# A change to a kernel

A Trainium2 kernel in Tile for eight cores. Each change is traced through the code before it is run; then its result is given, and at the end why.

## The inputs

From the reference program:

~~~python
D_MODEL = 2048
BATCH = 1
SEQ = 256
DEPTH = 1
GDN_HEADS = 16
GDN_HEAD_K = 128
GDN_HEAD_V = 128
GDN_CONV = 4
GDN_CHUNK = 64
QK_W = GDN_HEADS * GDN_HEAD_K
V_W = GDN_HEADS * GDN_HEAD_V
SC_WIDTH = 2048
SC_CONV = 3
D_FF = -(-8 * D_MODEL // (3 * 256)) * 256
EPS = 1e-6
IN_SIZES = (QK_W, QK_W, V_W, V_W, GDN_HEADS, GDN_HEADS, SC_WIDTH, SC_WIDTH, SC_WIDTH, D_MODEL, D_MODEL)
IN_WIDTH = sum(IN_SIZES)
kernel_name = "hybrid_gdn_shortconv_gated_merge"
_drawn_inputs = setup_float32
def setup_float32(seed: int = 0) -> dict:
    key = jax.random.key(0)
    ks = jax.random.split(key, 17)
    L = DEPTH
    nrm = lambda k, shape, fan_in: jax.random.normal(k, shape, jnp.float32) * (fan_in ** -0.5)
    gain = lambda k, shape: 1.0 + 0.02 * jax.random.normal(k, shape, jnp.float32)
    return {
        "x": jax.random.normal(ks[0], (BATCH, SEQ, D_MODEL), jnp.float32),
        "ln_mix_g": gain(ks[1], (L, D_MODEL)),
        "w_in": nrm(ks[2], (L, D_MODEL, IN_WIDTH), D_MODEL),
        "conv_qkv_w": nrm(ks[3], (L, GDN_CONV, 2 * QK_W + V_W), GDN_CONV),
        "A_log": jnp.log(jax.random.uniform(ks[4], (L, GDN_HEADS), jnp.float32, 1.0, 16.0)),
        "dt_bias": 0.1 * jax.random.normal(ks[5], (L, GDN_HEADS), jnp.float32),
        "gdn_norm_g": gain(ks[6], (L, GDN_HEAD_V)),
        "w_proj_a": nrm(ks[7], (L, V_W, D_MODEL), V_W),
        "conv_sc_w": nrm(ks[8], (L, SC_CONV, SC_WIDTH), SC_CONV),
        "w_proj_b": nrm(ks[9], (L, SC_WIDTH, D_MODEL), SC_WIDTH),
        "w_out": nrm(ks[10], (L, D_MODEL, D_MODEL), D_MODEL),
        "ln_ffn_g": gain(ks[11], (L, D_MODEL)),
        "w_gate": nrm(ks[12], (L, D_MODEL, D_FF), D_MODEL),
        "w_up": nrm(ks[13], (L, D_MODEL, D_FF), D_MODEL),
        "w_down": nrm(ks[14], (L, D_FF, D_MODEL), D_FF),
        "ln_final_g": gain(ks[15], (D_MODEL,)),
    }
def setup_float32(seed=0):
    import zlib
    import numpy as np
    out = dict(_drawn_inputs(seed))
    spreads = {}
    factors = {'dt_bias': 8.0, 'gdn_norm_g': 8.0, 'ln_ffn_g': 4.446, 'ln_final_g': 2.748}
    for name, (base, spread) in spreads.items():
        noise = np.random.default_rng([zlib.crc32(name.encode()), seed]).standard_normal(out[name].shape)
        drawn = base * np.exp(spread * noise) if base else spread * noise
        out[name] = __import__('jax').numpy.asarray(drawn.astype(out[name].dtype))
    for name, factor in factors.items():
        out[name] = (out[name] * factor).astype(out[name].dtype)
    return out
def setup_inputs():
    return {k: jnp.asarray(v).astype(jnp.bfloat16) for k, v in setup_float32(0).items()}
~~~

## The kernel

This version passes the check below. Parts that the changes do not touch are left out, as marked.

~~~python
import numpy as np
import ml_dtypes
import concourse.bass as bass
from concourse import mybir
AX = ("core_a", "core_b", "hbm")
BF = mybir.dt.bfloat16
F32 = mybir.dt.float32
AF = mybir.ActivationFunctionType
OP = mybir.AluOpType
AXX = mybir.AxisListType.X
D = 2048
KT = 16
EPS = 1e-6
GROUPS = [list(range(8))]
def input_shard_spec():
    col = (None, None, AX)
    return {
        "w_proj_a": col,
        "w_proj_b": col,
        "w_out": col,
        "w_gate": col,
        "w_up": col,
# ... lines 23 to 29 left out
def _consts():
    i = np.arange(128)
    cols = []
    cols.append((i[:, None] <= i[None, :]) * 1.0)
    low = lambda m: -1.0 * (
        (i[:, None] // (2 * m) == i[None, :] // (2 * m))
        & ((i[:, None] // m) % 2 == 1)
        & ((i[None, :] // m) % 2 == 0)
    )
    cols.append(low(1).T)
    for m in (2, 4, 8, 16, 32, 64):
        cols.append(low(m).reshape(128, 64 // m, 2, m)[:, :, 0, :].reshape(128, 64))
    return np.concatenate(cols, axis=1).astype(ml_dtypes.bfloat16)
def kernel(tc, ins, outs):
    nc = tc.nc
    out = outs[0]
    V, A, G, PE, SP = nc.vector, nc.scalar, nc.gpsimd, nc.tensor, nc.sync
    x = ins["x"][0]
    w_in = ins["w_in"][0]
    wa, wb, wo = ins["w_proj_a"][0], ins["w_proj_b"][0], ins["w_out"][0]
    wg, wu, wd = ins["w_gate"][0], ins["w_up"][0], ins["w_down"][0]
    cdram = nc.inline_tensor(_consts(), name="gdn_consts")
    import contextlib
    es = contextlib.ExitStack()
    with es, nc.allow_non_contiguous_dma(reason="small parameter loads"), nc.allow_low_precision(reason="bf16 operands"):
        per = es.enter_context(tc.sbuf_pool(name="per", bufs=1))
        wpool = es.enter_context(tc.sbuf_pool(name="w8", bufs=6))
        def P(shape, dt, name):
            return per.tile(shape, dt, name=name)
        wgu = P([128, KT, 1408], BF, "wgu")
        ex = [P([128, 8, 2, 128], BF, f"ex{i}") for i in range(6)]
        ob_all, oa_all, mg_all = ex[0:2], ex[2:4], ex[4:6]
        h_all = [P([128, 8, 256], BF, f"h_all{h}") for h in range(2)]
        s_all = [P([128, 8, 1 + h // 3 * 2], F32, f"s_all{h}") for h in range(4)]
        cst = P([128, 640], BF, "cst")
        idn = P([128, 2, 128], BF, "idn")
        negm_t = P([128, 128], F32, "negm")
        ident, ones, utri, negm, nm1T = idn[:, 0], idn[:, 1], cst[:, 0:128], negm_t[:], cst[:, 128:256]
        nmask = {m: cst[:, 256 + 64 * k:320 + 64 * k] for k, m in enumerate((2, 4, 8, 16, 32, 64))}
        xT_own = P([128, 2, 256], BF, "xT_own")
        vec = P([128, 49], F32, "vec")
        gmix, cw, csc, ng, gffn = vec[:, 0:16], vec[:, 16:40], vec[:, 40:46], vec[:, 46:47], vec[:, 47:49]
        gfin = P([128, 256], BF, "gfin")
        hT = [P([128, 2, 128], BF, f"hT{h}") for h in range(2)]
        tga = P([128, 2, 256], F32, "tga")
        tgb = P([128, 2, 256], F32, "tgb")
        hpay = [P([128, 256], BF, f"hpay{h}") for h in range(2)]
        mpay = [P([128, 2, 128], BF, f"mpay{h}") for h in range(2)]
        rbc = [P([128, 128], F32, f"rbc{h}") for h in range(2)]
        mhalf = P([128, 4], F32, "mhalf")
        phalf = P([128, 2, 2], F32, "phalf")
        warm = P([128, 128], BF, "warm")
        V.memset(warm[:], 0.0)
        G.memset(ident, 0.0)
        G.affine_select(out=ident, in_=ident, compare_op=OP.not_equal, fill=1.0, base=0, pattern=[[-1, 128]], channel_multiplier=1)
        V.memset(ones, 1.0)
        V.memset(mhalf[:], -0.5)
        V.memset(phalf[:], 0.5)
        stA = es.enter_context(contextlib.ExitStack())
        ccA = stA.enter_context(tc.collective(
            replica_groups=GROUPS,
            shared_outs=[t[:] for t in (*ex, *h_all, *s_all)],
            sems=16))
        semA = iter(ccA.sems)
        def rsqrt(dst, src, eps, scale=1.0):
            V.tensor_scalar(dst, src, scale, eps, OP.mult, OP.add)
            return G.tensor_tensor(dst, dst, mhalf[:, 0:dst.shape[1]], op=OP.pow)
        def dep(later, earlier, cls):
            tc.add_manual_dep(later.ins, earlier.ins.name,
                              mybir.DependencyInfo(cls, mybir.DependencyReason.DATA), reason="kernel order")
        def after(later, earlier):
            dep(later, earlier, mybir.DependencyClass.NoSync)
        stream = []
        def wdma(dst, src, ahead=5):
            i = SP.dma_start(out=dst, in_=src)
            if len(stream) >= ahead:
                dep(i, stream[-ahead], mybir.DependencyClass.Sync)
            if stream:
                after(i, stream[-1])
            stream.append(i)
            if 3 <= len(stream) < 9:
                dst, src = small.pop(0)
                after(SP.dma_start(out=dst, in_=src), i)
            return i
        def rms(dst, src):
            flat = src[:].rearrange("p r c -> p (r c)")
            i = V.tensor_scalar(flat, flat, 1.0, EPS, OP.mult, OP.add, accum_out=dst[:])
            G.tensor_tensor(dst[:], dst[:], mhalf[:, 0:1], op=OP.pow)
            return i
        def allgather(cc, sem, dst, src, pat):
            inc = cc.remote_dma_broadcast_einops(dst, src, remote_sem=sem, repeat=pat)
            cc.wait_inc(sem, inc, acquire=[dst])
        def send_part(cc, sem, dst, src, pat):
            return cc.remote_dma_broadcast_einops(dst, src, remote_sem=sem, repeat=pat)
        with contextlib.ExitStack() as early:
            ep = early.enter_context(tc.sbuf_pool(name="early", bufs=1))
            def E(shape, dt, name, tag=None):
                if tag:
                    return ep.tile(shape, dt, name=name, tag=tag, bufs=1)
                return ep.tile(shape, dt, name=name)
            def T2(shape, name):
                return ep.tile(shape, F32, name=name, tag="f2", bufs=4)
            def T1(shape, name):
                return ep.tile(shape, BF, name=name, tag="b1", bufs=3)
            xt = wpool.tile([128, 2, D], BF, name="xt", tag="w8")
            xnT = E([128, KT, 256], BF, "xnT")
            wab = E([128, KT, 32], BF, "wab")
            def load_x(eng, c):
                sl = slice(c * 512, (c + 1) * 512)
                return eng.dma_start(out=xt[:, :, sl], in_=x[:, sl].rearrange("(a p) f -> p a f", p=128))
            xi = [load_x(SP, c) for c in range(3)]
            for c in range(2):
                after(xi[c + 1], xi[c])
            vrowA = E([16, 128], BF, "vrowA")
            vrowB = E([9, 128], BF, "vrowB")
            cvr = E([4, 3, 256], BF, "cvr")
            alog = E([128, 2], BF, "alog")
            dtb = E([128, 2], BF, "dtb")
            A.dma_start(out=vrowA[:], in_=ins["ln_mix_g"][0].rearrange("(k p) -> k p", p=128))
            pid = nc.partition_id()
            small = [
                (cvr[:], ins["conv_qkv_w"][0].rearrange("t (s e) -> t s e", s=3)[:, :, bass.ds(pid * 256, 256)]),
                (vrowB[0:6, :], ins["conv_sc_w"][0].rearrange("t (h c) -> (t h) c", h=2)),
                (vrowB[6:7, :], ins["gdn_norm_g"][:, :]),
                (vrowB[7:9, :], ins["ln_ffn_g"][0].rearrange("(h c) -> h c", h=2)),
                (alog[:], ins["A_log"][0].partition_broadcast(128)),
                (dtb[:], ins["dt_bias"][0].partition_broadcast(128)),
            ]
            levels = (2, 4, 8, 16, 32, 64)
            Zn = {(m, a): E([128, 2, 128], BF, f"Zn{m}_{a}") for m in levels for a in range(2)}
            for m in levels:
                for a in range(2):
                    zero = G.memset(Zn[m, a][:], 0.0)
            def load_sq(src, name):
                t = wpool.tile([128, KT, 256], BF, name=name, tag="w8")
                for qd in range(4):
                    wdma(t[:, qd * 4:(qd + 1) * 4, :], src[qd * 512:(qd + 1) * 512, :].rearrange("(k p) c -> p k c", p=128))
                return t
            def load_in(off, name):
                return load_sq(w_in[:, bass.ds(pid * 256 + off, 256)], name)
            w_k = wpool.tile([128, KT, 256], BF, name="w_k", tag="w8")
            for qd in range(4):
                wdma(w_k[:, qd * 4:(qd + 1) * 4, :], w_in[qd * 512:(qd + 1) * 512, bass.ds(pid * 256 + 2048, 256)].rearrange("(k p) c -> p k c", p=128))
                if qd == 0:
                    after(stream[0], xi[2])
                if qd == 1:
                    after(load_x(SP, 3), stream[1])
            w_v = load_in(4096, "w_v")
            wdma(wab[:], w_in[:, 8192:8224].rearrange("(k p) c -> p k c", p=128))
            w_q = load_in(0, "w_q")
            wdma(cst[:], cdram[:, :])
            w_z = load_in(6144, "w_z")
            after(SP.dma_start(out=gfin[:], in_=ins["ln_final_g"][:].partition_broadcast(128)), stream[-1])
            w_ga = load_in(14368, "w_ga")
            w_c = load_in(8224 + 2048, "w_c")
            w_h = load_in(8224 + 4096, "w_h")
            w_b = load_in(8224, "w_b")
            w_gb = load_in(14368 + 2048, "w_gb")
            w_pa = load_sq(wa, "w_pa")
            w_pb = load_sq(wb, "w_pb")
            w_o = load_sq(wo, "w_o")
            wgu_parts = [(o, src, c0, wdt, k, kp)
                         for o, src, c0, wdt, kp in ((896, wg, 0, 256, 4), (1152, wu, 0, 256, 4), (0, wg, 256, 448, 2), (448, wu, 256, 448, 2))
                         for k in range(0, KT, kp)]
            def load_wgu(n, hold=None, ahead=3):
                for o, src, c0, wdt, k, kp in wgu_parts[:n]:
                    i = wdma(wgu[:, k:k + kp, o:o + wdt],
                             src[k * 128:(k + kp) * 128, c0:c0 + wdt].rearrange("(k p) c -> p k c", p=128), ahead)
                    if hold is not None:
                        dep(i, hold, mybir.DependencyClass.Sync)
                        hold = None
                del wgu_parts[:n]
            load_wgu(5)
            ps1 = early.enter_context(tc.psum_pool(name="psA", bufs=1))
            def proj_ps(name):
                return ps1.tile([128, 2, 256], F32, name=name, tag="proj", bufs=3)
            def big_ps(name, shape=(128, 4, 128), dt=F32):
                return ps1.tile(list(shape), dt, name=name, tag="big", bufs=3)
            def inv_ps(name, a, shape, dt=F32):
                return ps1.tile(list(shape), dt, name=name, tag=f"inv{a}", bufs=1)
            tsl = lambda a: slice(a * 128, (a + 1) * 128)
            A.preload_act_table_set("natural_log_exp_and_others")
            wps = proj_ps("wps")
            for i in range(21):
                PE.matmul(wps[:, 0, 0:128], warm[:], warm[:], start=True, stop=True)
            evacs, evacs_a = [], []
            seq = []
            def in_order(i):
                if seq:
                    after(i, seq[-1])
                seq[:] = [i]
                return i
            def transpose_x(c):
                for j in range(2):
                    if not j:
                        tp = big_ps("tpx", (128, 2, 256), BF)
                    elif c < 3:
                        tp = inv_ps("tpx", c % 2, (128, 2, 256), BF)
                    else:
                        tp = ps1.tile([128, 2, 256], BF, name="tpx", tag="proj", bufs=3)
                    k0 = c * 4 + j * 2
                    for k in range(2):
                        for a in range(2):
                            in_order(PE.transpose(tp[:, k, tsl(a)], xt[:, a, (k0 + k) * 128:(k0 + k + 1) * 128], ident))
                    if c == j == 0:
                        gps0 = big_ps("gps0", (128, 16), BF)
                        in_order(PE.transpose(gps0[:], vrowA[:], ident[0:16, 0:16]))
                        V.tensor_copy(gmix, gps0[:])
                    if j == 0:
                        evacs.append(V.tensor_tensor(xnT[:, k0:k0 + 2, :], tp[:], gmix[:, k0:k0 + 2].unsqueeze(2).to_broadcast([128, 2, 256]), OP.mult))
                    else:
                        for k in range(2):
                            ev_a = A.activation(xnT[:, k0 + k, :], tp[:, k, :], AF.Copy, scale=gmix[:, k0 + k:k0 + k + 1])
                        evacs_a.append(ev_a)
            kps = [proj_ps(f"kps{ct}")[:, 0, :] for ct in range(2)]
            def project_k(c):
                for k in range(4 * c, 4 * c + 4):
                    for ct in range(2):
                        in_order(PE.matmul(kps[ct], w_k[:, k, ct * 128:(ct + 1) * 128], xnT[:, k, :], start=(k == 0), stop=(k == KT - 1)))
            for c in range(3):
                transpose_x(c)
            project_k(0)
            project_k(1)
            transpose_x(3)
            xop = inv_ps("xop", 0, (128, 2, 256), BF)
            for ct in range(2):
                for a in range(2):
                    in_order(PE.transpose(xop[:, ct, tsl(a)], xt[:, a, bass.ds(pid * 256 + ct * 128, 128)], ident))
            project_k(2)
            project_k(3)
            ss = E([128, 2, 4], F32, "ss")
            rs = E([128, 2], F32, "rs")
            junkA = T1([128, 512], "junkA")
            junkV = T1([128, 512], "junkV")
            for c in range(4):
                sl = slice(c * 512, (c + 1) * 512)
                i = V.scalar_tensor_tensor(junkV[:], xt[:, 0, sl], 1.0, xt[:, 0, sl], OP.mult, OP.mult, accum_out=ss[:, 0, c:c + 1])
                ia = A.activation(junkA[:], xt[:, 1, sl], AF.Square, accum_out=ss[:, 1, c:c + 1])
                if c:
                    after(i, evacs[max(c, 2)])
                    after(ia, evacs_a[max(c, 2)])
            V.reduce_sum(rs[:], ss[:], axis=AXX)
            after(rsqrt(rs[:], rs[:], EPS, 1.0 / D), zero)
            after(A.activation(xT_own[:], xop[:], AF.Copy), ia)
            rb = E([128, 256], F32, "rb")
            rb2 = E([128, 256], F32, "rb2")
            def row_broadcast(dst, src, n):
                dgf = T2([128, n, 128], "dgf")
                dg = T1([128, 2, n, 128], "dg")
                for i in range(n):
                    V.tensor_scalar(dgf[:, i, :], ident, src[:, i:i + 1], None, OP.mult)
                V.tensor_copy(dg[:, 0], dgf[:])
                V.tensor_tensor(dg[:, 1], dgf[:], dg[:, 0], OP.subtract)
                rp = big_ps("rp", (128, n * 128))
                for i in range(2):
                    mm = PE.matmul(rp[:], ones, dg[:, i].rearrange("p n t -> p (n t)"), start=(i == 0), stop=(i == 1))
                A.activation(dst, rp[:], AF.Copy)
                return mm
            vps2 = [proj_ps("vps0")[:, 0, :]]
            def project_v(ct, k0=0, k1=KT):
                for k in range(k0, k1):
                    in_order(PE.matmul(vps2[ct], w_v[:, k, ct * 128:(ct + 1) * 128], xnT[:, k, :], start=(k == 0), stop=(k == KT - 1)))
            project_v(0, 0, 8)
            pst = big_ps("pst", (128, 40), BF)
            for s in range(3):
                for h in range(2):
                    i = s * 2 + h
                    in_order(PE.transpose(pst[:, i * 4:i * 4 + 4], cvr[:, s, h * 128:(h + 1) * 128], ident[0:4, 0:4]))
            in_order(PE.transpose(pst[:, 24:33], vrowB[:], ident[0:9, 0:9]))
            project_v(0, 8, 16)
            in_order(row_broadcast(rb[:], rs, 2))
            V.tensor_copy(vec[:, 16:49], pst[:, 0:33])
            V.tensor_scalar(ng, ng, float(np.sqrt(128.0)), None, OP.mult)
            gffn2 = E([128, 2], F32, "gffn2")
            V.tensor_scalar(gffn2[:], gffn, 0.5, None, OP.mult)
            A.activation(rb2[:], rb[:], AF.Square)
            rbb = rb[:].unsqueeze(1).to_broadcast([128, 2, 256])
            last_mm, mms = [], []
            def proj(w, name):
                ps = proj_ps(name)
                mms.clear()
                for ct in range(2):
                    for k in range(KT):
                        i = PE.matmul(ps[:, ct, :], w[:, k, ct * 128:(ct + 1) * 128], xnT[:, k, :], start=(k == 0), stop=(k == KT - 1))
                        mms.append(i)
                last_mm[:] = [i]
                return ps
            vps2.append(big_ps("vps1", (128, 256))[:])
            project_v(1)
            abps = big_ps("abps", (128, 2, 32))
            for a in range(2):
                for k in range(KT):
                    PE.matmul(abps[:, a, :], xnT[:, k, tsl(a)], wab[:, k, :], start=(k == 0), stop=(k == KT - 1))
            ab = E([128, 2, 2, 2], F32, "ab")
            abv = abps[:].rearrange("p a (j e) -> p a j e", j=2)[:, :, :, bass.ds(pid * 2, 2)]
            for a in range(2):
                V.tensor_scalar(ab[:, a], abv[:, a], rs[:, a:a + 1], None, OP.mult)
            b_, a_ = ab[:, :, 0, :], ab[:, :, 1, :]
            beta = E([128, 2, 2], F32, "beta")
            e0 = A.activation(beta[:], b_, AF.Exp, scale=-1.0)
            nega = E([128, 2], F32, "nega")
            after(A.activation(nega[:], alog[:], AF.Exp), e0)
# ... lines 332 to 334 left out
            y = E([128, 2, 2], F32, "y")
            V.tensor_tensor(y[:], a_, dtb[:].unsqueeze(1).to_broadcast([128, 2, 2]), OP.add)
            sp = E([128, 2, 2], F32, "sp")
            A.activation(sp[:], y[:], AF.Abs)
            A.activation(sp[:], sp[:], AF.Exp, scale=-1.0)
            A.activation(sp[:], sp[:], AF.Ln, bias=1.0)
            V.scalar_tensor_tensor(sp[:], y[:], 0.0, sp[:], OP.max, OP.add)
            gg = E([128, 2, 2], F32, "gg")
            V.tensor_tensor(gg[:], sp[:], nega[:].unsqueeze(1).to_broadcast([128, 2, 2]), OP.mult)
            ghi = E([128, 2, 2], BF, "ghi")
            glo = E([128, 2, 2], BF, "glo")
            V.tensor_copy(ghi[:], gg[:])
            split = V.tensor_tensor(glo[:], gg[:], ghi[:], OP.subtract)
            gbc = ep.tile([128, 2, 4, 128], BF, name="gbc", tag="f2", bufs=4)
            G.tensor_copy(gbc[:, 0], ghi[:].rearrange("p a h -> p (a h)").unsqueeze(2).to_broadcast([128, 4, 128]))
            G.tensor_copy(gbc[:, 1], glo[:].rearrange("p a h -> p (a h)").unsqueeze(2).to_broadcast([128, 4, 128]))
            gps = big_ps("gps", (128, 3, 2))
            for a in range(2):
                PE.matmul(gps[:, a, :], utri, ghi[:, a, :], start=True, stop=False)
                PE.matmul(gps[:, a, :], utri, glo[:, a, :], start=False, stop=True)
            PE.matmul(gps[:, 2, :], ones, ghi[:, 0, :], start=True, stop=False)
            PE.matmul(gps[:, 2, :], ones, glo[:, 0, :], start=False, stop=True)
            Gc = E([128, 3, 2], F32, "Gc")
            V.tensor_copy(Gc[:], gps[:])
            grow = big_ps("grow")
            for u in range(4):
                PE.matmul(grow[:, u, :], gbc[:, 0, u, :], utri, start=True, stop=False)
                PE.matmul(grow[:, u, :], gbc[:, 1, u, :], utri, start=False, stop=True)
            DT = E([128, 4, 128], F32, "DT")
            after(V.tensor_scalar(negm, utri, 1e30, -1e30, OP.mult, OP.add), split)
# ... lines 365 to 378 left out
            def evac_pre(ps, name):
                pre = ep.tile([128, 2, 259], BF, name=name + "_pre", tag="pre", bufs=3)
                G.memset(pre[:, :, 0:3], 0.0)
                for h in range(2):
                    V.tensor_tensor(pre[:, h, 3:], ps[h], rb[:], OP.mult)
                return pre
            def conv_silu(pre, s, name):
                acc = T2([128, 2, 256], name + "_acc")
                r = E([128, 2, 256], BF, name)
                for h in range(2):
                    c0 = (s * 2 + h) * 4
                    if s == 1:
                        V.tensor_scalar(acc[:, h, :], pre[:, h, 0:256], cw[:, c0:c0 + 1], None, OP.mult)
                    else:
                        A.activation(acc[:, h, :], pre[:, h, 0:256], AF.Copy, scale=cw[:, c0:c0 + 1])
                    for t in range(1, 4):
                        V.scalar_tensor_tensor(acc[:, h, :], pre[:, h, t:t + 256], cw[:, c0 + t:c0 + t + 1], acc[:, h, :], OP.mult, OP.add)
                    after(A.activation(r[:, h, :], acc[:, h, :], AF.Silu), tbl)
                return r
            kpre = evac_pre(kps, "k")
            vpre = evac_pre(vps2, "v")
            kT = conv_silu(kpre, 1, "kT")
            ksq = T1([128, 2, 256], "ksq")
            for h in range(2):
                A.activation(ksq[:, h, :], kT[:, h, :], AF.Square)
            KK = big_ps("KK")
            for h in range(2):
                for a in range(2):
                    PE.matmul(KK[:, a * 2 + h, :], kT[:, h, tsl(a)], kT[:, h, tsl(a)], start=True, stop=True)
            kss = big_ps("kss", (128, 2, 2))
            for u in range(4):
                a, h = u // 2, u % 2
                PE.matmul(kss[:, a, h:h + 1], ksq[:, h, tsl(a)], ones[:, 0:1], start=True, stop=True)
            nk2 = E([128, 2, 2], F32, "nk2")
            V.tensor_scalar(nk2[:], kss[:], EPS, None, OP.add)
            snk = E([128, 2, 2], F32, "snk")
            G.tensor_tensor(snk[:], nk2[:], phalf[:], op=OP.pow)
# ... lines 416 to 418 left out
            AT = E([128, 4, 128], BF, "AT", "s3")
            XX = [E([128, 2, 2, 128], BF, f"XX{a}", f"s{4 + a}") for a in range(2)]
            def bc2(m):
                return m.unsqueeze(1).to_broadcast([128, 2, 128])
            for a in range(2):
                for h in range(2):
                    u = a * 2 + h
                    V.scalar_tensor_tensor(AT[:, u, :], KK[:, u, :], c1[:, a, h:h + 1], DT[:, u, :], OP.mult, OP.mult)
                t1 = T1([128, 2, 128], f"t1_{a}")
                V.tensor_tensor(t1[:], AT[:, 2 * a:2 * a + 2, :], bc2(nm1T), OP.mult)
                V.tensor_tensor(XX[a][:, 1], t1[:], bc2(ident), OP.add)
                xp = inv_ps("xp0", a, (128, 2, 128))
                for h in range(2):
                    PE.matmul(xp[:, h, :], XX[a][:, 1, h, :], ident, start=True, stop=True)
                xx_copy = A.activation(XX[a][:, 0], xp[:], AF.Copy)
            def par(ap, m, odd):
                return ap.rearrange("p (b two m) -> p b two m", two=2, m=m)[:, :, odd, :]
            def par2(ap, m, odd):
                return ap.rearrange("p h (b two m) -> p h b two m", two=2, m=m)[:, :, :, odd, :]
            def cmp2(ap, m):
                return ap.rearrange("p h (b m) -> p h b m", m=m)
            zp_first = None
            for m in levels:
                for a in range(2):
                    zp = inv_ps("zp", a, (128, 2, 64))
                    for h in range(2):
                        i = PE.matmul(zp[:, h, :], AT[:, 2 * a + h, :], par(XX[a][:, 0, h, :], m, 0), start=True, stop=True)
                        zp_first = zp_first or i
                    mk = nmask[m].rearrange("p (b m) -> p b m", m=m).unsqueeze(1).to_broadcast([128, 2, 64 // m, m])
                    V.tensor_tensor(par2(Zn[m, a][:], m, 0), cmp2(zp[:], m), mk, OP.mult)
                    xp = inv_ps("xp", a, (128, 2, 2, 64))
                    if m < 64:
                        for h in range(2):
                            PE.matmul(xp[:, 0, h, :], XX[a][:, 1, h, :], par(Zn[m, a][:, h, :], m, 0), start=True, stop=True)
                    for h in range(2):
                        PE.matmul(xp[:, 1, h, :], Zn[m, a][:, h, :], par(XX[a][:, 1, h, :], m, 1), start=True, stop=True)
                    for w in ((0, 1) if m < 64 else (1,)):
                        dst = par2(XX[a][:, w], m, w)
                        V.tensor_tensor(dst, dst, cmp2(xp[:, w], m), OP.add)
            vT = conv_silu(vpre, 2, "vT")
            vtp = big_ps("vtp", (128, 8, 128), BF)
            for h in range(2):
                for a in range(2):
                    PE.transpose(vtp[:, 4 + a * 2 + h, :], kT[:, h, tsl(a)], ident)
            for h in range(2):
                for a in range(2):
                    PE.transpose(vtp[:, a * 2 + h, :], vT[:, h, tsl(a)], ident)
            vtok = E([128, 4, 128], BF, "vtok", "s0")
            kdec = E([128, 2, 128], BF, "kdec", "h0")
            kneg = E([128, 2, 128], BF, "kneg", "h1")
            for h in range(2):
                after(A.activation(kneg[:, h, :], vtp[:, 6 + h, :], AF.Copy, scale=neG[:, h:h + 1]), xx_copy)
                A.activation(kdec[:, h, :], vtp[:, 4 + h, :], AF.Copy, scale=kd[:, h:h + 1])
            for u in range(4):
                A.activation(vtok[:, u, :], vtp[:, u, :], AF.Copy, scale=snk[:, u // 2, u % 2:u % 2 + 1])
            qps = proj(w_q, "qps")
            qT = conv_silu(evac_pre([qps[:, h, :] for h in range(2)], "q"), 0, "qT")
            qsq = E([128, 2, 256], BF, "qsq", "s1")
            A.activation(qsq[:], qT[:], AF.Square, scale=float(np.sqrt(EPS * 128 * 128)))
            yp = inv_ps("yp", 0, (128, 2, 128))
            u0 = E([128, 2, 128], BF, "u0")
            u1 = E([128, 2, 128], BF, "u1")
            for h in range(2):
                PE.matmul(yp[:, h, :], XX[0][:, 1, h, :], vtok[:, h, :], start=True, stop=True)
            for h in range(2):
                V.tensor_scalar(u0[:, h, :], yp[:, h, :], c1[:, 0, h:h + 1], None, OP.mult)
            wps1 = inv_ps("wps1", 1, (128, 2, 128))
            for h in range(2):
                PE.matmul(wps1[:, h, :], kneg[:, h, :], XX[1][:, 1, h, :], start=True, stop=True)
            wT = E([128, 2, 128], BF, "wT")
            A.activation(wT[:], wps1[:], AF.Copy)
            sps = inv_ps("sps", 0, (128, 2, 128))
            for h in range(2):
                PE.matmul(sps[:, h, :], kdec[:, h, :], u0[:, h, :], start=True, stop=True)
            S = E([128, 2, 128], BF, "S")
            A.activation(S[:], sps[:], AF.Copy)
            yp1 = inv_ps("yp1", 1, (128, 2, 128))
            for h in range(2):
                PE.matmul(yp1[:, h, :], XX[1][:, 1, h, :], vtok[:, 2 + h, :], start=True, stop=False)
                PE.matmul(yp1[:, h, :], wT[:, h, :], S[:, h, :], start=False, stop=True)
            for h in range(2):
                V.tensor_scalar(u1[:, h, :], yp1[:, h, :], c1[:, 1, h:h + 1], None, OP.mult)
            zps = proj(w_z, "zps")
            zs = T2([128, 2, 256], "zs")
            A.activation(zs[:], zps[:], AF.Copy)
            G.tensor_tensor(zs[:], zs[:], rbb, op=OP.mult)
            after(A.activation(zs[:], zs[:], AF.Silu), tbl)
            A.activation(zs[:], zs[:], AF.Copy, scale=ng)
            gaps = proj(w_ga, "gaps")
            after(zp_first, mms[-3])
            A.activation(tga[:], gaps[:], AF.Copy)
            G.tensor_tensor(tga[:], tga[:], rbb, op=OP.mult)
            after(A.activation(tga[:], tga[:], AF.Tanh, scale=0.5), tbl)
            cps = proj(w_c, "cps")
            c_sb = E([128, 2, 256], F32, "c_sb", "xg")
            A.activation(c_sb[:], cps[:], AF.Copy)
            G.tensor_tensor(c_sb[:], c_sb[:], rb2[:].unsqueeze(1).to_broadcast([128, 2, 256]), op=OP.mult)
            KQ = big_ps("KQ")
            for u in range(4):
                a, h = u // 2, u % 2
                i = PE.matmul(KQ[:, u, :], kT[:, h, tsl(a)], qT[:, h, tsl(a)], start=True, stop=True)
                if u == 0:
                    after(i, last_mm[0])
# ... lines 522 to 524 left out
            V.tensor_tensor(qdT[:], qT[:, :, 128:256], eGrow[:], OP.mult)
            hps = proj(w_h, "hps")
            ypre = E([128, 2, 258], F32, "ypre")
            G.memset(ypre[:, :, 0:2], 0.0)
            V.tensor_tensor(ypre[:, :, 2:], hps[:], c_sb[:], OP.mult)
            yc = E([128, 2, 256], F32, "yc")
            for h in range(2):
                A.activation(yc[:, h, :], ypre[:, h, 0:256], AF.Copy, scale=csc[:, h:h + 1])
                for t in range(1, 3):
                    V.scalar_tensor_tensor(yc[:, h, :], ypre[:, h, t:t + 256], csc[:, 2 * t + h:2 * t + h + 1], yc[:, h, :], OP.mult, OP.add)
# ... lines 535 to 537 left out
            for a in range(2):
                oT = inv_ps(f"oT{a}", a, (128, 2, 128))
                for h in range(2):
                    if a == 0:
                        PE.matmul(oT[:, h, :], u0[:, h, :], atT[:, h, :], start=True, stop=True)
                    else:
                        PE.matmul(oT[:, h, :], S[:, h, :], qdT[:, h, :], start=True, stop=False)
                        PE.matmul(oT[:, h, :], u1[:, h, :], atT[:, 2 + h, :], start=False, stop=True)
                osq = T1([128, 2, 128], f"osq{a}")
                A.activation(osq[:], oT[:], AF.Square)
                oss = big_ps("oss", (128, 2))
                for h in range(2):
                    PE.matmul(oss[:, h:h + 1], qsq[:, h, tsl(a)], ones[:, 0:1], start=True, stop=False)
                    PE.matmul(oss[:, h:h + 1], osq[:, h, :], ones[:, 0:1], start=False, stop=True)
                ro = E([128, 2], F32, f"ro{a}")
                rsqrt(ro[:], oss[:], EPS * 128 * 128 * EPS)
                dro = T1([128, 2, 128], f"dro{a}")
                for h in range(2):
                    V.tensor_scalar(dro[:, h, :], ident, ro[:, h:h + 1], None, OP.mult)
                oz = T2([128, 2, 128], f"oz{a}")
                V.tensor_tensor(oz[:], oT[:], zs[:, :, tsl(a)], OP.mult)
                rop = inv_ps("rop", a, (128, 256))
                rop_mm[a] = PE.matmul(rop[:], ones, dro[:].rearrange("p h t -> p (h t)"), start=True, stop=True)
                oa_op = V.tensor_tensor(oa[a][:], rop[:].rearrange("p (h t) -> p h t", h=2), oz[:], OP.mult)
            bps = proj(w_b, "bps")
            ob = [E([128, 2, 128], BF, f"ob{h}") for h in range(2)]
            load_wgu(4, oa_op)
            trig = None
            for a in range(2):
                V.tensor_tensor(ob[a][:], bps[:, :, tsl(a)], yc[:, :, tsl(a)], OP.mult)
                for dst, src in ((oa_all, oa), (ob_all, ob)):
                    if a == 0 or dst is oa_all:
                        sem, inc = next(semA), []
                    inc.append(send_part(ccA, sem, dst[a][:], src[a][:], "R p j t -> S p R j t"))
                    if trig is not None:
                        after(ccA.last_trigger, trig)
                    trig = ccA.last_trigger
                    if a == 0:
                        ccA.wait_inc(sem, sum(inc), acquire=[dst[a][:]])
            ccA.wait_inc(sem, sum(inc), acquire=[oa_all[1][:], ob_all[1][:]])
            xg = E([128, 2, 256], F32, "xg", "xg")
            for ct in range(2):
                A.activation(xg[:, ct], xT_own[:, ct], AF.Copy, scale=gffn[:, ct:ct + 1])
            gbps = proj(w_gb, "gbps")
            after(rop_mm[0], mms[9])
            after(rop_mm[1], mms[26])
            V.tensor_tensor(tgb[:], gbps[:], rbb, OP.mult)
            after(A.activation(tgb[:], tgb[:], AF.Tanh, scale=0.5), tbl)
            def half(w, src, hf, name, evac, pieces=((0, 0, 128), (1, 0, 128)), hook=None):
                for ct, t0, t1 in pieces:
                    ps = (proj_ps if ct and not t0 else big_ps)(name)
                    ps = ps[:, 0, 0:t1 - t0]
                    for k in range(KT):
                        i = PE.matmul(ps, w[:, k, ct * 128:(ct + 1) * 128], src[hf][:, k // 2, k % 2, t0:t1], start=(k == 0), stop=(k == KT - 1))
                        if k == 0 and t0:
                            after(i, fence_h[0])
                        if hook and (ct, k) == (1, 5):
                            hook(i)
                    fence_h[:] = [i]
                    evac(ct, ps, slice(t0, t1))
            fence_h = []
            for hf in range(2):
                m1 = T2([128, 2, 128], f"m1_{hf}")
                tb = T2([128, 2, 128], f"tb{hf}")
                def evac_a(ct, ps, ts):
                    V.scalar_tensor_tensor(m1[:, ct], tga[:, ct, tsl(hf)], 1.0, ps, OP.add, OP.mult)
                def evac_b(ct, ps, ts):
                    gs = slice(hf * 128 + ts.start, hf * 128 + ts.stop)
                    V.scalar_tensor_tensor(tb[:, ct, ts], tgb[:, ct, gs], 1.0, ps, OP.add, OP.mult)
                    i = V.tensor_tensor(mpay[hf][:, ct, ts], m1[:, ct, ts], tb[:, ct, ts], OP.add)
                    if hf == 1:
                        inc.append(send_part(ccA, sem, mg_all[hf][:, :, ct, ts], mpay[hf][:, ct, ts], "R p t -> S p R t"))
# ... lines 610 to 617 left out
                else:
                    ccA.wait_inc(sem, sum(inc), acquire=[mg_all[hf][:]])
            hsqs, hold_h = [], []
            def send_ss(hf, behind=None):
                hs = big_ps("hs", (128, 1))
                for ct in range(2):
                    i = PE.matmul(hs[:], hsqs[hf][:, ct, :], ones[:, 0:1], start=(ct == 0), stop=(ct == 1))
                    if behind is not None:
                        after(i, behind)
                hss = E([128, 1], F32, f"hss{hf}")
                V.tensor_copy(hss[:], hs[:])
                allgather(ccA, next(semA), s_all[hf][:], hss[:], "R p f -> S p R f")
            for hf in range(2):
                hsq = E([128, 2, 128], BF, f"hsq{hf}", f"h{hf}")
                def evac_h(ct, ps, ts):
                    csl = slice(ct * 128, (ct + 1) * 128)
                    i = V.scalar_tensor_tensor(hpay[hf][:, csl], ps, gffn2[:, ct:ct + 1], xg[:, ct, tsl(hf)], OP.mult, OP.add)
                    V.scalar_tensor_tensor(hT[hf][:, ct], ps, 0.5, xT_own[:, ct, tsl(hf)], OP.mult, OP.add)
                    if hf == 0:
                        hold_h[:] = [i]
                        inc.append(send_part(ccA, sem, h_all[hf][:, :, csl], hpay[hf][:, csl], "R p f -> S p R f"))
                    A.activation(hsq[:, ct], hT[hf][:, ct], AF.Square, scale=float(D) ** -0.5)
                sem, inc = next(semA), []
                half(w_o, mg_all, hf, "ho", evac_h, hook=(lambda i: send_ss(0, i)) if hf else None)
                if hf == 0:
                    ccA.wait_inc(sem, sum(inc), acquire=[h_all[hf][:]])
                else:
                    allgather(ccA, sem, h_all[hf][:], hpay[hf][:], "R p f -> S p R f")
# ... lines 646 to 649 left out
            for q in range(3):
                t = wpool.tile([128, 2, 8, 256], BF, name=f"wd{q}", tag="w8")
# ... lines 652 to 667 left out
            def gate_up(hf, pr):
                hx = h_all[hf]
                py = pay[hf][pr] if pr < 2 else None
                def mm(ps, c0):
                    for k in range(KT):
                        i = PE.matmul(ps, wgu[:, k, c0:c0 + 128], hx[:, k // 2, (k % 2) * 128:(k % 2) * 128 + 128], start=(k == 0), stop=(k == KT - 1))
                        if k == 0 and block_end:
                            after(i, block_end[0])
                    block_end[:] = [i]
                    return i
                gp = ps1.tile([128, 4, 128], F32, name="gp", tag="proj", bufs=3)
# ... lines 679 to 722 left out
                if pr < 2:
                    ff_inc.append(send_part(ccA, ff_sem[0], ff[hf][pr][:], py[:], "R p j t -> S p R j t"))
                    if (pr, hf) == (1, 0):
                        ccA.wait_inc(ff_sem[0], sum(ff_inc), acquire=[t[:] for t in (ff[0][0], ff[1][0], ff[0][1])])
                elif hf == 0:
                    allgather(ccA, next(semA), ff[0][2][:, :, 0, :], pay4[0][:], "R p t -> S p R t")
                else:
                    ff_inc.append(send_part(ccA, ff_sem[0], ff[1][2][:, :, 1, :], pay5[:], "R p t -> S p R t"))
                    ff_inc.append(send_part(ccA, ff_sem[0], ff[1][2][:, :, 0, :], pay4[1][:], "R p t -> S p R t"))
                    ccA.wait_inc(ff_sem[0], sum(ff_inc), acquire=[ff[1][1][:], ff[1][2][:]])
                    for h, own in ((0, lo), (1, hi)):
                        for r, dst in ((0, lo), (1, hi)):
# ... lines 735 to 764 left out
            for hf in range(2):
# ... lines 766 to 768 left out
                for p, (c0, w) in enumerate((((0, 256),), ((0, 128), (128, 96), (224, 32)))[hf]):
# ... lines 770 to 773 left out
                    def square():
                        return A.activation(hj[:], dp, AF.Square, scale=float(D) ** -0.5, accum_out=os_[:, p:p + 1])
# ... lines 776 to 790 left out
                    inc.append(send_part(ccA, semo, oall[:, :, sl], opay[hf][:, sl], "R p f -> S p R f"))
                ccA.wait_inc(semo, sum(inc), acquire=[oall[:]])
                so = E([128, 1], F32, f"so{hf}")
                flat = sall[:].rearrange("p r c -> p (r c)")
# ... lines 795 to 810 left out
~~~

## The check

Each version is built for the chip and then run in the instruction-level simulator with its race detector on. The run must end, and the outputs must be finite and agree with the reference within bounds. A version can fail by a data race, a semaphore race, a deadlock, NaN or inf, wrong values, a read of memory that it has not written, or a refusal by the build. The simulator fills memory that was never written with NaN and refuses most reads of bytes that still belong to an earlier tile. Tile gives a tile its slot at its first write; tiles of one tag take their slots in the order in which the code first writes them, while other ready work may be reordered; a deadlock over slots is found when the kernel is built.

## Change 1, to the kernel above

~~~diff
--- before.py
+++ after.py
@@ -131,12 +131,13 @@
                 return ep.tile(shape, F32, name=name, tag="f2", bufs=4)
             def T1(shape, name):
                 return ep.tile(shape, BF, name=name, tag="b1", bufs=3)
-            xt = wpool.tile([128, 2, D], BF, name="xt", tag="w8")
+            xt = wpool.tile([128, KT, 256], BF, name="xt", tag="w8")
+            xsq = wpool.tile([128, KT, 256], BF, name="xsq", tag="w8")
             xnT = E([128, KT, 256], BF, "xnT")
             wab = E([128, KT, 32], BF, "wab")
             def load_x(eng, c):
                 sl = slice(c * 512, (c + 1) * 512)
-                return eng.dma_start(out=xt[:, :, sl], in_=x[:, sl].rearrange("(a p) f -> p a f", p=128))
+                return eng.dma_start_transpose(out=xt[:, 4 * c:4 * c + 4, :], in_=x[:, sl])
             xi = [load_x(SP, c) for c in range(3)]
             for c in range(2):
                 after(xi[c + 1], xi[c])
@@ -219,58 +220,29 @@
                     after(i, seq[-1])
                 seq[:] = [i]
                 return i
-            def transpose_x(c):
-                for j in range(2):
-                    if not j:
-                        tp = big_ps("tpx", (128, 2, 256), BF)
-                    elif c < 3:
-                        tp = inv_ps("tpx", c % 2, (128, 2, 256), BF)
-                    else:
-                        tp = ps1.tile([128, 2, 256], BF, name="tpx", tag="proj", bufs=3)
-                    k0 = c * 4 + j * 2
-                    for k in range(2):
-                        for a in range(2):
-                            in_order(PE.transpose(tp[:, k, tsl(a)], xt[:, a, (k0 + k) * 128:(k0 + k + 1) * 128], ident))
-                    if c == j == 0:
-                        gps0 = big_ps("gps0", (128, 16), BF)
-                        in_order(PE.transpose(gps0[:], vrowA[:], ident[0:16, 0:16]))
-                        V.tensor_copy(gmix, gps0[:])
-                    if j == 0:
-                        evacs.append(V.tensor_tensor(xnT[:, k0:k0 + 2, :], tp[:], gmix[:, k0:k0 + 2].unsqueeze(2).to_broadcast([128, 2, 256]), OP.mult))
-                    else:
-                        for k in range(2):
-                            ev_a = A.activation(xnT[:, k0 + k, :], tp[:, k, :], AF.Copy, scale=gmix[:, k0 + k:k0 + k + 1])
-                        evacs_a.append(ev_a)
+            gps0 = big_ps("gps0", (128, 16), BF)
+            in_order(PE.transpose(gps0[:], vrowA[:], ident[0:16, 0:16]))
+            V.tensor_copy(gmix, gps0[:])
+            for i in range(24):
+                in_order(PE.matmul(wps[:, 0, 0:128], warm[:], warm[:], start=True, stop=True))
+            for k in range(KT):
+                V.tensor_scalar(xnT[:, k, :], xt[:, k, :], gmix[:, k:k + 1], None, OP.mult)
+            for c in range(4):
+                ia = A.activation(xsq[:, 4 * c:4 * c + 4, :], xt[:, 4 * c:4 * c + 4, :], AF.Square)
             kps = [proj_ps(f"kps{ct}")[:, 0, :] for ct in range(2)]
             def project_k(c):
                 for k in range(4 * c, 4 * c + 4):
                     for ct in range(2):
                         in_order(PE.matmul(kps[ct], w_k[:, k, ct * 128:(ct + 1) * 128], xnT[:, k, :], start=(k == 0), stop=(k == KT - 1)))
-            for c in range(3):
-                transpose_x(c)
-            project_k(0)
-            project_k(1)
-            transpose_x(3)
-            xop = inv_ps("xop", 0, (128, 2, 256), BF)
-            for ct in range(2):
-                for a in range(2):
-                    in_order(PE.transpose(xop[:, ct, tsl(a)], xt[:, a, bass.ds(pid * 256 + ct * 128, 128)], ident))
-            project_k(2)
-            project_k(3)
-            ss = E([128, 2, 4], F32, "ss")
+            for c in range(4):
+                project_k(c)
             rs = E([128, 2], F32, "rs")
-            junkA = T1([128, 512], "junkA")
-            junkV = T1([128, 512], "junkV")
-            for c in range(4):
-                sl = slice(c * 512, (c + 1) * 512)
-                i = V.scalar_tensor_tensor(junkV[:], xt[:, 0, sl], 1.0, xt[:, 0, sl], OP.mult, OP.mult, accum_out=ss[:, 0, c:c + 1])
-                ia = A.activation(junkA[:], xt[:, 1, sl], AF.Square, accum_out=ss[:, 1, c:c + 1])
-                if c:
-                    after(i, evacs[max(c, 2)])
-                    after(ia, evacs_a[max(c, 2)])
-            V.reduce_sum(rs[:], ss[:], axis=AXX)
-            after(rsqrt(rs[:], rs[:], EPS, 1.0 / D), zero)
-            after(A.activation(xT_own[:], xop[:], AF.Copy), ia)
+            ssp = inv_ps("ssp", 0, (128, 2))
+            for a in range(2):
+                for k in range(KT):
+                    in_order(PE.matmul(ssp[:, a:a + 1], xsq[:, k, tsl(a)], ones[:, 0:1], start=(k == 0), stop=(k == KT - 1)))
+            after(rsqrt(rs[:], ssp[:], EPS, 1.0 / D), zero)
+            V.tensor_copy(xT_own[:], xt[:, bass.ds(pid * 2, 2), :])
             rb = E([128, 256], F32, "rb")
             rb2 = E([128, 256], F32, "rb2")
             def row_broadcast(dst, src, n):
~~~

### Trace

**Step 1. The hunks in order.**
- Tiles: `xt` goes from `[128, 2, D]` (token-major) to `[128, KT, 256]` (feature-major). A new `xsq` of the same shape joins tag `w8` of `wpool`, which has `bufs=6`.
- `load_x`: a plain DMA becomes `eng.dma_start_transpose` on SP, from `[256, 512]` of `x` to `xt[:, 4c:4c+4, :]`.
- `transpose_x` goes, with its `big`, `inv` and `proj` PSUM tiles and the lists `evacs` and `evacs_a`. `gps0` stays. 24 filler matmuls into `wps`, 16 V multiplies into `xnT` and 4 ScalarE squares into `xsq` arrive.
- `xop`, `ss`, `junkA`, `junkV` and the reduce go. `ssp` (`inv0`, `[128, 2]`) with 32 ordered matmuls arrives. `rsqrt` reads `ssp`, and `xT_own` becomes a V copy from `xt` at `bass.ds(pid * 2, 2)`.

**Step 2. Is the transposing load legal, and is its layout right?** The dtype is 2-byte, the destination is SBUF, the issuer is SP (HWDGE), and the 256 rows are a multiple of 16. These meet the constraints the Trainium skill gives under DMA: Bandwidth & Descriptors. Chunk c=0 fills k=0..3, c=3 fills k=12..15; then `xt[p, k, t] = x[t, 128k+p]`, the shape that `xnT[:, k, :]` needs. All four transposes are issued from SP, so they are one descriptor stream, and that page's warning about two transposing streams does not bite among them. How the builder splits a three-dimensional output is not stated there; nothing printed speaks against it.

**Step 3. Values of the replaced arithmetic.** `gmix[:, k:k+1]` is a per-partition scalar, and partition is now the feature inside block k, as before. `gmix` is written from `gps0` before the 16 multiplies. The own slice is features `pid*256 + ct*128 + p`, which is block `pid*2 + ct`; for pid=7 that is blocks 14 and 15, in bounds. `ssp[:, a]` sums over k and partitions of `xsq[:, k, tsl(a)]` against ones, giving one value per token on the partition axis, the form `rs[:, a:a+1]` had. Squares rounded to bf16 and summed over 2048 terms average out.

**Step 4. Do the two groups in the `ssp` bank disturb each other?** Column 0 runs k=0..15 completely, then column 1 starts. The second start clears bits, not data, and nothing more is accumulated into column 0. `in_order` keeps that sequence on PE. Closed. `rsqrt` reads PSUM on VectorE with one tensor input, then GpSimd works only on `rs` and `mhalf` in SBUF. Legal.

**Step 5. Fillers.** The 24 extra matmuls write `wps[:, 0, 0:128]`, a tile already held, with `start=True, stop=True` from `warm`, set by a memset. They write before `kps0` and `kps1` take the other two `proj` slots. Nothing reads them. Harmless.

**Step 6. When does each `w8` tile get its slot?** The slot is taken at the first write, in code order of first writes. `xsq` is created second, but its first write is `ia = A.activation(xsq[:, 4 * c:4 * c + 4, :], ...)`, which stands after `ps1`, `wps` and all the loads through `w_o`. The printed order of first writes is therefore:
1. `xt`, 2. `w_k`, 3. `w_v`, 4. `w_q`, 5. `w_z`, 6. `w_ga`: six slots full.
7. `w_c`, 8. `w_h`, 9. `w_b`, 10. `w_gb`, 11. `w_pa`, 12. `w_pb`, 13. `w_o`.
14. `xsq`.
Thus `xsq` can be placed only after eight releases, with `w_c` through `w_o` served first.

**Step 7. Can those eight releases happen without `xsq`?** Go through the six holders.
- `xt`: its readers include the four squares that write `xsq`. Those cannot run until `xsq` has a slot. Not released.
- `w_k`: read by `project_k(0)` to `project_k(3)`. They need `xnT`, from `xt` and `gmix` only, and precede the `ssp` matmuls in `in_order`. `w_k` can be released, so `w_c` takes its slot. A suspicion that the block falls at `w_c` itself would be wrong; the block falls one later.
- `w_v`: read by `project_v(0, 0, 8)`, whose matmuls pass through `in_order`, after the 32 `ssp` matmuls. Those read `xsq`. Not released.
- `w_q`: read by `proj(w_q, "qps")`. Its PSUM tile has tag `proj` with three slots, first written in the order `wps`, `kps0`, `kps1`, `vps0`, `qps`. `vps0` is first written by `project_v`, behind `ssp`. So `qps` gets no slot before `vps0`. In addition `kps` is freed only by `evac_pre`, which reads `rb`, made from `rs`, made from `ssp`. Not released.
- `w_z`, `w_ga`: `zps` and `gaps` come later in the same `proj` order. Not released.
- `w_c`, once placed, is read by `cps`, later still.
So exactly one of the eight is available. `w_h` waits for a second slot, and `w_b` to `w_o` queue behind it.

**Step 8. The closed circle.** `w_h` needs a `w8` slot. Every holder waits on an `xsq` access: `xt` directly, `w_v` through the `ssp` matmuls, the others through the `proj` slots. `xsq` needs a slot that comes only after `w_h` through `w_o` have theirs. No engine reordering helps, because the order within the tag is fixed.

**Step 9. Why did the earlier form not circle?** The old `xt` readers were PE transposes and square sums into `junkA` and `junkV`, both tag `b1` of another pool, so `xt` was released with no further `w8` slot. The removed lines carried no wait that would open the circle, and the new form made `xt`'s own reader a late claimant of the same tag.

**Step 10. Remaining places.** The removed `after(i, evacs[...])` edges were NoSync order hints only. The V copy with a register-held block offset starts at a multiple of 512 bytes, aligned for bf16. `ia` has no printed reader after the change; the left-out lines cannot be checked for it. SBUF does not grow in `w8`: the shape has the same 8 KiB and the six slots stay.

**Step 11. Weighing.** The arithmetic and the transpose look sound. The slot circle is certain on every schedule, and it is met while the kernel is being built, before any data is compared. The forecast is a deadlock over the `w8` slots.

Verdict before the run: it deadlocks (chance of passing: 4 in 100).

### Result

The version deadlocked.

~~~text
concourse.bass_interp.DeadlockException: Deadlock detected!
Tile w_h_230 (needed by I-231, InstDMACopy from kernel.py::104) is waiting for a slot of tag 'w8' of pool 'w8' (bufs=6); all of that tag's slots are held by w_c_225, w_ga_220, w_q_208, w_v_198, w_z_214, xt_146.
If the tiles on a line above must be live at the same time, raise bufs= for their tag or give some of them another tag.
Core 0, ins I-232, InstDMACopy from kernel.py::104 deadlocked waiting for instruction I-231, InstDMACopy from kernel.py::104 to start in instruction I-232
Core 0, ins I-233, InstDMACopy from kernel.py::104 deadlocked waiting for instruction I-232, InstDMACopy from kernel.py::104 to start in instruction I-233
Core 0, ins I-238, InstDMACopy from kernel.py::104 deadlocked waiting for instruction I-231, InstDMACopy from kernels/tile
~~~

## Trying a fix

Steps 6 to 8 found it: `w_h_230` waits on tag `w8`, whose six holders are `xt_146`, `w_v_198`, `w_q_208`, `w_z_214`, `w_ga_220` and `w_c_225`. The late first write of `xsq` must move ahead of the claims that fill the tag.

~~~diff
--- before.py
+++ after.py
@@ -176,4 +176,7 @@
                 if qd == 1:
                     after(load_x(SP, 3), stream[1])
+            A.preload_act_table_set("natural_log_exp_and_others")
+            for c in range(4):
+                A.activation(xsq[:, 4 * c:4 * c + 4, :], xt[:, 4 * c:4 * c + 4, :], AF.Square)
             w_v = load_in(4096, "w_v")
             wdma(wab[:], w_in[:, 8192:8224].rearrange("(k p) c -> p k c", p=128))
@@ -210,5 +213,4 @@
                 return ps1.tile(list(shape), dt, name=name, tag=f"inv{a}", bufs=1)
             tsl = lambda a: slice(a * 128, (a + 1) * 128)
-            A.preload_act_table_set("natural_log_exp_and_others")
             wps = proj_ps("wps")
             for i in range(21):
@@ -228,6 +230,4 @@
             for k in range(KT):
                 V.tensor_scalar(xnT[:, k, :], xt[:, k, :], gmix[:, k:k + 1], None, OP.mult)
-            for c in range(4):
-                ia = A.activation(xsq[:, 4 * c:4 * c + 4, :], xt[:, 4 * c:4 * c + 4, :], AF.Square)
             kps = [proj_ps(f"kps{ct}")[:, 0, :] for ct in range(2)]
             def project_k(c):
~~~

The first six claims become `xt`, `w_k`, `xsq`, `w_v`, `w_q`, `w_z`. Then `xt`, `w_k` and `xsq` are released without a later slot, for `w_ga`, `w_c` and `w_h`. SBUF does not grow, and the table preload still precedes the squares. The deadlock may have hidden a fault in the transposing load's layout or in its ordering against remote traffic, and a left-out line may name a removed variable. These are smaller risks. Chance of passing: 76 in 100.

The patched version failed with a data race.

~~~text
   bass_rust.RaceCondition: Serialization hazard on a cycle of cores: each core sends the next a remote DMA, all can be in flight at once, and on each core one crossbar transpose can be in flight together with the DMA that arrives and the one it sends.
   core 0 > core 1: I-141 (complete once core 1's semaphore $255 >= 4); core 1's transpose I-150 (complete once core 1's semaphore $122 >= 16)
   core 1 > core 0: I-141 (complete once core 0's semaphore $255 >= 16); core 0's transpose I-150 (complete once core 0's semaphore $122 >= 16)
~~~

### A second try, on top of the first

The slot deadlock is gone; a second fault that it hid now shows. The race detector finds remote I-141 from core 0 to core 1 and from core 1 to core 0, each possibly in flight with transpose I-150 on both cores. The numbering, with `xt_146` between them, puts I-141 likely in the opening of `tc.collective`, as its ready signal, ahead of the loads. Change 1 set this off with `dma_start_transpose` in `load_x`: a plain DMA has no such hazard with remote writes. A transpose cannot tell when a peer's signal lands, so delaying it locally closes little. The repair must complete all four transposes before this core sends its signal. Then no core has a transpose in flight together with its own send, and peers' data sends, which need that signal, come later still.

~~~diff
--- before.py
+++ after.py
@@ -86,4 +86,10 @@
         V.memset(mhalf[:], -0.5)
         V.memset(phalf[:], 0.5)
+        xt = wpool.tile([128, KT, 256], BF, name="xt", tag="w8")
+        def load_x(eng, c):
+            sl = slice(c * 512, (c + 1) * 512)
+            return eng.dma_start_transpose(out=xt[:, 4 * c:4 * c + 4, :], in_=x[:, sl])
+        xi = [load_x(SP, c) for c in range(4)]
+        V.tensor_copy(ex[0][:, 0, 0, 0:16], xt[:, :, 0])
         stA = es.enter_context(contextlib.ExitStack())
         ccA = stA.enter_context(tc.collective(
@@ -132,13 +138,8 @@
             def T1(shape, name):
                 return ep.tile(shape, BF, name=name, tag="b1", bufs=3)
-            xt = wpool.tile([128, KT, 256], BF, name="xt", tag="w8")
             xsq = wpool.tile([128, KT, 256], BF, name="xsq", tag="w8")
             xnT = E([128, KT, 256], BF, "xnT")
             wab = E([128, KT, 32], BF, "wab")
-            def load_x(eng, c):
-                sl = slice(c * 512, (c + 1) * 512)
-                return eng.dma_start_transpose(out=xt[:, 4 * c:4 * c + 4, :], in_=x[:, sl])
-            xi = [load_x(SP, c) for c in range(3)]
-            for c in range(2):
+            for c in range(3):
                 after(xi[c + 1], xi[c])
             vrowA = E([16, 128], BF, "vrowA")
@@ -173,7 +174,5 @@
                 wdma(w_k[:, qd * 4:(qd + 1) * 4, :], w_in[qd * 512:(qd + 1) * 512, bass.ds(pid * 256 + 2048, 256)].rearrange("(k p) c -> p k c", p=128))
                 if qd == 0:
-                    after(stream[0], xi[2])
-                if qd == 1:
-                    after(load_x(SP, 3), stream[1])
+                    after(stream[0], xi[3])
             A.preload_act_table_set("natural_log_exp_and_others")
             for c in range(4):
~~~

The copy reads a value from every block of `xt`, so it follows all four transposes, and it writes `ex[0]`, a shared output that must be free before the ready signal. No slot or space is added, and the order of `w8` claims stays. The patch fails if the opening does not wait for earlier writes to its shared outputs, or if I-141 is something else. The transposed layout and the values are still untested. Chance of passing: 62 in 100.

The patched version passed the check.

The run confirms the order: with the transposes, the copy and the later opening of `tc.collective` together, the cycle is gone; the patched version was not run on a chip. The two patches together cure both faults. The second gives up the overlap of the opening with the loads of `x`, and the fourth load's place among those of `w_k`. In the first try "must move ahead" is too strong: a tag with free slots would also do. In the second try "must complete" is too strong as well: transposes that start only after the remote writes have completed would also keep the two apart. Nor is it true that a transpose cannot tell when a peer's signal lands: the message names semaphore 255 of the receiving core, whose count shows that, and a transpose could be made to wait for it.

## Why change 1 failed

By the check's rule, a tag's tiles are first written in code order, so the releases that a late claimant needs, for itself and for the claimants before it, may not depend on that claimant. Before the change the square sums of `xt` went to `junkA` and `junkV` in tag `b1`, outside the tag of the weights.

The second fault comes from the transposing load. The Trainium skill, under Debugging Trainium Hangs, says that remote writes, semaphore-only ones included, can close a cycle of cores and hang the DMA engines where each core has a crossbar transpose in flight together with the write that arrives and the one it sends. A core that completes its transposes before its first send breaks that cycle. The former plain DMA of `x` did not transpose, so it needed no such order.

On a chip. The build stops while the instructions are being ordered, so no program exists and nothing reaches a chip.

The trace in hindsight. Steps 6 to 8 decided the first verdict and hold: `xsq` is fourteenth by first write, one release lets `w_c` in, and `w_h` blocks. Step 1 is wrong in one detail: the lists `evacs` and `evacs_a` do not go, because no hunk removes `evacs, evacs_a = [], []`; only their uses go, and the lists stay empty. Step 2 weighed the transposing loads only against one another, not against the collective's remote writes, so step 11 called the transpose sound too early; the deadlock hid that fault. The patched version keeps the transposing loads, the V multiplies, the fillers, the `ssp` groups and the `xT_own` copy. Its pass settles, for the simulator, the layout that step 2 left open, steps 3 to 5, and the copy's offset and the readers of `ia` in step 10.

To carry over. When a scratch tile joins a tag shared with prefetched weights, list the tag's tiles by first write, not by `tile()` call, and check whether the releases that the scratch tile needs can happen before any of its own writers and readers run. When a plain load becomes a transposing one, check it also against every remote write that the core sends or receives, ready signals included.
